# A change to a kernel

A Trainium2 kernel in raw Bass. Each change is traced through the code before it is run; then its result is given, and at the end why.

## The inputs

From the reference program:

~~~python
D_MODEL = 1024
BATCH = 1
SEQ = 256
DEPTH = 2
N_A_LAYERS = DEPTH // 2
N_B_LAYERS = DEPTH - N_A_LAYERS
LRU_WIDTH = 1280
LRU_BLOCK = 256
LRU_HEADS = LRU_WIDTH // LRU_BLOCK
CONV_WIDTH = 4
LRU_C = 8.0
N_HEADS = 8
N_KV_HEADS = 4
HEAD_DIM = 128
KV_GROUP = N_HEADS // N_KV_HEADS
MOBA_BLOCK = 256
MOBA_TOPK = 3
Q_CHUNK = 16
REL_BUCKETS = 32
REL_MAX_DIST = 128
D_FF = -(-8 * D_MODEL // (3 * 256)) * 256
RMS_EPS = 1e-6
NEG_INF = -1e30
N_META = 16
CHUNK = 128
PAD = CHUNK - N_META
EPS = 1e-6
CONV_A_WIDTH = D_MODEL
CONV_A_K = 3
SSD_HEAD_DIM = 64
SSD_HEADS = D_MODEL // SSD_HEAD_DIM
SSD_INNER = SSD_HEADS * SSD_HEAD_DIM
SSD_GROUPS = 4
SSD_STATE = 128
SSD_CONV_K = 4
SSD_CONV_DIM = SSD_INNER + 2 * SSD_GROUPS * SSD_STATE
RET_HEADS = 4
RET_QK_DIM = 256
RET_V_DIM = D_MODEL // RET_HEADS
RET_WIDTH = RET_HEADS * RET_V_DIM
ROPE_BASE = 10000.0
SB_HEADS = 8
SB_HEAD_DIM = D_MODEL // SB_HEADS
SB_WIDTH = SB_HEADS * SB_HEAD_DIM
N_BRANCH = 4
BRANCH_WIDTH = D_MODEL
def setup_inputs(seed=0):
    out = dict(first_inputs(seed))
    for name, value in second_inputs(seed + 1).items():
        if name != "x":
            out[name + "_2"] = value
    return out
def setup_inputs(seed=0):
    import zlib
    import numpy as np
    out = dict(_drawn_inputs(seed))
    spreads = {}
    factors = {'norm_mix': 4.208,
     'norm_ffn': 3.295,
     'lru_b_gates': 8.0,
     'kv_mod_b': 3.901,
     'kv_norm': 8.0,
     'ssd_conv_b_2': 2.855,
     'ssd_norm_2': 3.995,
     'norm_ffn_post_2': 3.164}
    for name, (base, spread) in spreads.items():
        noise = np.random.default_rng([zlib.crc32(name.encode()), seed]).standard_normal(out[name].shape)
        drawn = base * np.exp(spread * noise) if base else spread * noise
        out[name] = __import__('jax').numpy.asarray(drawn.astype(out[name].dtype))
    for name, factor in factors.items():
        out[name] = (out[name] * factor).astype(out[name].dtype)
    return out
~~~

## The kernel

This version passes the check below. Parts that the changes do not touch are left out, as marked.

~~~python
from collections import namedtuple
from contextlib import ExitStack
import numpy as np
import concourse.bass as bass
from concourse import mybir
F32 = mybir.dt.float32
F32R = mybir.dt.float32r
ALU = mybir.AluOpType
ACT = mybir.ActivationFunctionType
AX = mybir.AxisListType
P = 128
D = 1024
SEQ = 256
META = 16
TOK = META + SEQ
DT8 = D // P
LRU = 1280
LT = LRU // P
FF = 2816
FT = FF // P
EPS = 1e-6
BANKS = 4
NS = 8
HI_AHEAD = 6
# ... lines 25 to 51 left out
Chunk = namedtuple("Chunk", "g t part at kb final slot gen cut")
class Phase:
    def __init__(self, name, kind, n, rhs="H", parts=(8,), off=0, T=TOK, l=0, t0=0, norm=None, lead=1, mods=0,
                 raw=0, raw_of=None, raw_rhs=None, plain=False, quiet=0, late=0, spare=False):
        self.name, self.kind, self.n, self.parts, self.rhs = name, kind, n, parts, rhs
        self.off, self.T, self.l, self.t0, self.norm, self.lead, self.mods = off, T, l, t0, norm, lead, mods
        self.raw, self.raw_of, self.raw_rhs = raw, raw_of, raw_rhs
        self.plain, self.quiet, self.late = plain, quiet, late
        self.spare = spare or lead == 4 and (raw > 0 or name.startswith("mix_out"))
        self.lead_in = 2 if raw_of in SHIFT else 0
        pair = kind in ("glu", "cx", "merge", "merge_split", "rotate")
        self.units = n // 2 if pair else n
        self.count = {s: self.units for s in SIGNALS.get(kind, ())}
        if raw and kind in ("act", "vtok"):
            self.count["gated"] = raw
        if raw and kind == "glu":
            self.count["gated"] = self.count["joined"] = raw // 2
    def order(self):
        if self.kind in ("merge", "merge_split"):
            return [(t, 0) for t in (0, 2, 4, 6, 1, 3, 5, 7)] + \
                [(4 * i + j, 0) for i in range(2, self.n // 4) for j in (0, 2, 1, 3)]
        if len(self.parts) > 1:
            parts = range(len(self.parts))
            if self.kind == "resid":
                return [(t, q) for q in parts for t in range(4)] + [(t, q) for t in range(4, self.n) for q in parts]
            return [(4 * i + j, q) for i in range(self.n // 4) for q in parts for j in range(4)]
        return [(t, 0) for t in range(self.n)]
    def groups(self):
        if self.kind in ("merge", "merge_split"):
            return [[x] for x in self.seq[:4]] + [self.seq[4:6], self.seq[6:8]] + [[x] for x in self.seq[8:]]
        return [self.seq[:self.lead]] + [[x] for x in self.seq[self.lead:]]
# ... lines 83 to 88 stand in the diff
           "glu": ("high", "low"), "conv_gate": ("high", "low"), "merge_split": ("mixed", "high", "low"),
# ... lines 90 to 99 stand in the diff
          Phase("kv_v", "vtok", 4, mods=4, raw=4, raw_of="kv", raw_rhs="HX", plain=True, **seq),
          Phase("q", "act", 8, "Y", **seq),
          Phase("attn_out", "resid", 8, norm="ffn1", lead=4, **seq),
          Phase("ffn_up1", "glu", 44, lead=4, mods=8, raw=4, raw_of="ffn1", raw_rhs="RA", **seq),
          Phase("ffn_down1", "resid", 8, "F", (8, 8, 6), norm="pre0", **seq)]
    for l in range(2):
        tail = seq if l else {}
        ph += [Phase(f"a_cx{l}", "cx", 16, l=l, off=14 * l, T=TOK - 14 * l, lead=4, raw=16, raw_of=f"pre{l}", raw_rhs="RB"), Phase(f"a_b{l}", "conv_gate", 8, l=l, **tail),
               Phase(f"up_a{l}", "merge", 16, "HY", l=l, **tail),
               Phase(f"dt{l}", "dt", 1, parts=(1,), plain=True, l=l), Phase(f"s_x{l}", "conv_silu", 8, l=l),
               Phase(f"s_bc{l}", "conv_silu", 8, l=l, t0=8), Phase(f"s_z{l}", "act", 8, l=l, **tail),
               Phase(f"r_q{l}", "rotate", 8, l=l, **tail), Phase(f"r_k{l}", "rotate", 8, l=l),
               Phase(f"r_v{l}", "vtok", 8, l=l), Phase(f"up_b{l}", "merge", 16, "HB", l=l, **tail),
               Phase(f"r_g{l}", "act", 8, l=l, **tail),
               Phase(f"b_v{l}", "vtok", 8, l=l), Phase(f"b_kq{l}", "act", 16, l=l),
               Phase(f"up_c{l}", "merge", 16, "HR", l=l, **tail),
               Phase(f"up_d{l}", "merge_split", 16, "HY", l=l, **tail),
               Phase(f"mix_out{l}", "act", 8, "M", l=l, norm=f"post{l}", lead=4, **tail),
               Phase(f"ffn_up{2 + l}", "glu", 44, l=l, lead=4, raw=44, raw_of=f"fpre{l}", raw_rhs="H", **tail),
               Phase(f"ffn_down{2 + l}", "act", 8, "F", (8, 8, 6), l=l, norm=f"fpost{l}", **tail)]
    count = {s: 0 for s in ("mixed", "high", "low", "turned", "copied", "gated", "joined")}
    used, first, ring, g, cut = [0] * (BANKS + 2), 0, 0, 0, 0
    for p in ph:
# ... lines 123 to 126 left out
        tiles = list(dict.fromkeys(t for t, _ in p.order()))
        p.bank, p.use, p.slot = [0] * p.n, [0] * p.n, [0] * p.n
        for i, t in enumerate(tiles):
            p.slot[t] = (ring + i) % BANKS
            if p.spare and i in (2, 3):
                b = BANKS + i - 2
            else:
                b = (first + i - 2 * (p.spare and i > 3)) % BANKS
# ... lines 135 to 139 left out
        first = (first + p.n + p.n % 2 - 2 * p.spare) % BANKS
        p.seq = []
        for t, q in p.order():
            p.seq.append(Chunk(g, t, q, sum(p.parts[:q]), p.parts[q], q == len(p.parts) - 1, g % NS, g // NS, None if p.plain else cut))
            g, cut = g + 1, cut + (not p.plain)
        m = len(p.seq) - p.quiet
        if p.kind == "resid":
# ... lines 147 to 155 stand in the diff
        p.mod_tiles = []
        for n in p.mods_at:
            p.mod_tiles.append(list(range(at, at + n)))
            at += n
    assert at == MOD_TILES, at
    return ph
class Own:
# ... lines 163 to 167 left out
    def wait(self, ins=None, back=0):
        if ins is not None:
# ... lines 170 to 178 left out
def two_layer_pair(nc, a, out):
    ph = plan()
    by = {p.name: p for p in ph}
    ctx = ExitStack()
    with ctx:
        base = nc.sbuf_base + 31 & ~31
        top = [base]
        def place(name, shape, dt=F32, at=None):
            size = int(np.prod(shape[1:])) * 4
            if at is None:
                at = top[0]
                top[0] = at + (size + 31 & ~31)
            assert at + size <= nc.sbuf_usable_end, (name, at + size - nc.sbuf_usable_end)
# ... lines 192 to 200 left out
        Hh = place("h_hi", [P, DT8, TOK], F32R)
        Hl = place("h_lo", [P, DT8, TOK], F32R)
        HX = place("h_raw", [P, DT8, TOK], at=hx_at)
# ... lines 204 to 206 left out
        M = place("merged", [P, DT8, TOK])
        BT = place("bias_t", [P, 8, SEQ], at=m_at)
        M2 = place("lru_m2", [P, LT - 2, SEQ], at=m_at)
# ... lines 210 to 225 left out
        def tiles(name, shape, tile, dt=F32):
            return place(name, shape, dt, at=region + (int(tile * TOK) * 4 + 31 & ~31))
        Fh, Fl = tiles("f_hi", [P, FT, TOK], 0, F32R), tiles("f_lo", [P, FT, TOK], FT, F32R)
        RAh, RAl = tiles("ra_hi", [P, DT8, TOK], 28, F32R), tiles("ra_lo", [P, DT8, TOK], 36, F32R)
        RBh, RBl = tiles("rb_hi", [P, DT8, TOK], 48, F32R), tiles("rb_lo", [P, DT8, TOK], 56, F32R)
        R1, SUM1 = tiles("rstd_final", [P, SEQ], 44), tiles("sum1", [P, TOK], 45)
        META8, SUM2 = tiles("meta_scaled", [P, DT8, META], 46), tiles("sum2", [P, TOK], 47)
        MW8 = place("mod_raw_first", [P, MOD_FIRST, D], at=region)
        MW = tiles("mod_raw", [P, MOD_RING, D], 50)
# ... lines 235 to 240 stand in the diff
        AL, APT = tiles("a_logits", [P, 2, 384], 32), tiles("a_probs_t", [P, 2, 384], 35)
        U = tiles("u", [P, DT8, TOK + 2], 16)
        XS, BC, Z = tiles("s_xs", [P, 8, TOK], 16), tiles("s_bc", [P, 8 * TOK], 24), tiles("s_z", [P, 8, TOK], 32)
        XT = tiles("s_xdt", [P, 3, D], 40)
        CB = tiles("s_cb", [P, 4, PACK], 0)
        SE = tiles("s_decay", [P, 3, PACK], 6.4)
        SQ, SR = tiles("s_squares", [P, 2, TOK], 11.3), tiles("s_roots", [P, 2, TOK], 13.4)
        YBh, YBl = tiles("yb_hi", [P, DT8, TOK], 16, F32R), tiles("yb_lo", [P, DT8, TOK], 32, F32R)
        AB = tiles("acs_rows", [P, 8, TOK], 24)
        SD = tiles("s_dt", [16, 7, TOK], 6.4)
        RSQ, RRT = tiles("r_squares", [P, 8, TOK], 16), tiles("r_roots", [P, 4, TOK], 24)
        RQ, RK = tiles("r_q", [P, 8 * TOK], 51.3), tiles("r_k", [P, 8 * TOK], 59.3)
        RV, RG, RP = tiles("r_v", [P, 3, D], 40), tiles("r_g", [P, 8, TOK], 0), tiles("r_p", [P, 2, PACK], 8)
        YRh, YRl = tiles("yr_hi", [P, DT8, TOK], 32, F32R), place("yr_lo", [P, DT8, TOK], F32R, at=s8_at)
        BK, BV, BQ = tiles("b_k", [P, 8 * TOK], 16), tiles("b_v", [P, 3, D], 40), tiles("b_q", [P, 8 * TOK], 24)
        ZS, SA, SS, SW = (tiles(n, [P, 2, PACK], 51.5 + 3.25 * i) for i, n in enumerate(("b_z", "b_a", "b_s", "b_w")))
        SSh, SSl = tiles("b_s_hi", [P, 2, PACK], 64.5, F32R), tiles("b_s_lo", [P, 2, PACK], 51.5 + 3.25 * 2, F32R)
        ONESR, SUFR = tiles("ones_exact", [P, P], 67.75, F32R), tiles("suffix_exact", [P, P], 68.25, F32R)
        Mh, Ml = tiles("m_hi", [P, DT8, TOK], 16, F32R), tiles("m_lo", [P, DT8, TOK], 24, F32R)
# ... lines 260 to 268 left out
        sig = {s: sem(s) for s in ("mixed", "high", "low", "turned", "copied", "gated", "joined")}
# ... lines 270 to 275 left out
        squares_added, squares2 = sem("squares_added"), sem("squares2")
        scale_ready, raw_hi, raw_lo, root1_ready = sem("scale_ready"), sem("raw_hi"), sem("raw_lo"), sem("root1_ready")
        squares, sum_done, rstd_ready = sem("squares"), sem("sum_done"), sem("rstd_ready")
        scaled, h_hi, h_lo, x_new = sem("scaled"), sem("h_hi_ready"), sem("h_lo_ready"), sem("x_new")
# ... lines 280 to 286 stand in the diff
            "decay_exp", "decay_mix", "head_y", "y_taken", "y_gated", "y_squared", "y_sq", "y_sum", "y_rstd", "y32",
            "v_centered", "ret_s", "ret_p", "ret_y", "ret_copy", "sb_s", "sb_z", "sb_soft", "sb_strict", "sb_high", "sb_sp", "sb_r",
            "sb_logw", "sb_w", "sb_we", "sb_o")}
        stored, tapped, tail_clear, merged = sem("stored"), sem("tapped"), sem("tail_clear"), sem("merged")
        stat_no = {n: i for i, n in enumerate(["mix0", "ffn0", "kv", "ffn1", "pre0", "post0", "fpre0", "fpost0", "pre1",
                                               "post1", "fpre1", "fpost1"])}
        raw_first, low_first, at, low_at = {}, {}, 0, 0
        for n in ("ffn0", "kv", "ffn1", "pre0", "fpre0", "pre1", "fpre1"):
# ... lines 295 to 297 left out
                low_first[n] = low_at + (n in SHIFT or n == "pre0")
                low_at = low_first[n] + DT8
        split_no = {n: i for i, n in enumerate(["ffn0", "mix1", "ffn1", "pre0", "pre1"])}
        x_no = {n: i for i, n in enumerate(["post0", "fpost0", "post1", "fpost1"])}
# ... lines 302 to 308 stand in the diff
        incl = CS[:, CCOL["incl"]:CCOL["incl"] + PACK]
        strict = CS[:, CCOL["strict"]:CCOL["strict"] + PACK]
        cos, sin = (CS[:, CCOL[n]:CCOL[n] + TOK] for n in ("cos", "sin"))
        GS, SPL, SPT, SPW, SPL2, DTT, ATC, AMX, ASM, EAL, EPSC, EA, EPSQ, SHC, VM = \
# ... lines 313 to 321 left out
        chunks_all = [(p, x) for p in ph for x in p.seq]
        def make_low(eng, g):
            if g >= len(chunks_all):
                return
            x = chunks_all[g][1]
            if x.cut is None:
                return
            eng.wait_ge(hi_ready, x.cut + 1)
            eng.tensor_tensor(w_lo[:, x.slot, 0:x.kb * P], raw[:, x.slot, 0:x.kb * P],
                              w_hi[:, x.slot, 0:x.kb * P].bitcast(F32), ALU.subtract).then_inc(lo_ready, 1)
        block = ctx.enter_context(nc.Block())
        @block.sync
        def _(sp):
# ... lines 335 to 354 left out
            lead = by["lru_x"].lead
            for k in range(1, DT8):
                if k - 1 < lead:
# ... lines 358 to 360 left out
            mods_of = [m for p in ph for m in p.mod_tiles]
            for p, x in chunks_all:
                if x.g >= lead:
# ... lines 364 to 368 left out
                if p.name.startswith("s_bc") and x is p.seq[4]:
# ... lines 370 to 373 left out
                if p.name.startswith("r_q") and x is p.seq[7]:
                    sp.wait_ge(side["cb_done"], 4 * (p.l + 1))
                    sp.dma_start(AB[:, :, :], acs_rows[p.l][8:16].unsqueeze(0).to_broadcast([P, 8, TOK])).then_inc(side["acs_high"], 16)
                if p.name == "lru_y" and x is p.seq[0]:
                    sp.wait_ge(side["bias_edge"], 1)
                    sp.wait_ge(side["bias_row"], 8)
                    sp.dma_start(bias_rows.rearrange("h p n -> p h n"), RW[:, :, :]).then_inc(side["bias_out"], 16)
                if p.name == "ffn_up0" and x is p.seq[12]:
# ... lines 382 to 384 left out
                if p.name == "ffn_up0" and x is p.seq[20]:
                    sp.wait_ge(side["bias_out"], 16)
                    sp.wait_ge(side["lru_y32"], LT)
# ... lines 388 to 403 left out
        def _(pe):
# ... lines 405 to 415 left out
            def plain(ps, x, wcol, rhs, k, off, n, first, last):
                return pe.matmul(ps, raw[:, x.slot, wcol * P:(wcol + 1) * P], rhs[0][:, k, off:off + n], start=first, stop=last)
            def weights(x):
                if x.cut is None:
                    pe.wait_ge(raw_ready[x.slot], 16 * (x.gen + 1))
                else:
                    pe.wait_ge(lo_ready, x.cut + 1)
            def step_logits(p):
                x = p.seq[0]
# ... lines 425 to 431 left out
            def gates(p, x):
# ... lines 433 to 435 left out
                if t % 2 == 0:
                    pe.wait_ge(sig["mixed"], by["lru_x"].base["mixed"] + t + 2)
                for g in range(2):
                    for k in range(2):
                        last = plain(bank[s][:, g * SEQ:(g + 1) * SEQ], x, 2 * g + k, rhs_of["XC"],
                                     2 * (t // 2) + k, 0, SEQ, k == 0, k == 1)
                last.then_inc(chunk_done, 1)
            def lead_group(xs, before):
                last_step = DT8 - 1
                for k in range(DT8):
# ... lines 446 to 448 left out
                    for i, x in enumerate(xs):
                        if i > k:
                            continue
                        ps = bank[by["lru_x"].bank[x.t]][:, 0:SEQ]
                        if i == k or k == 0:
                            weights(x)
                        for j in range(0 if i == k else k, k + 1):
                            last = plain(ps, x, j, rhs_of["HX"], j, META, SEQ, j == 0, j == last_step)
                        if k == last_step:
                            last.then_inc(chunk_done, 1)
            def group(p, xs, ready, seen, beside=None):
                for x in xs:
# ... lines 461 to 467 stand in the diff
                        beside[k]()
                    for x in xs:
                        if k >= x.kb:
                            continue
                        raw = x.t < p.raw
                        if raw:
                            if k + 1 > seen[1]:
                                seen[1] = k + 1
                                if p.plain:
# ... lines 477 to 479 left out
                        elif ready is not None and (not merge or x.t % 2) and x.at + k + 1 > seen[0]:
# ... lines 481 to 484 left out
                        product = plain if p.plain else three
# ... lines 486 to 489 left out
            def raw_group(p, xs, seen, beside):
# ... lines 491 to 494 left out
                for at, (k, some) in enumerate(steps):
                    if beside is not None and at in beside:
# ... lines 497 to 501 left out
                    for x in some:
# ... lines 503 to 506 left out
                        if p.plain:
                            last = plain(ps, x, k, rhs, k, off, n, k == 0, k == DT8 - 1)
# ... lines 509 to 512 left out
                    if p.plain:
# ... lines 514 to 550 left out
            def attention():
                def scores(h):
                    if h >= 2:
                        pe.wait_ge(side["att_p"], h - 1)
                    else:
                        pe.wait_ge(sig["copied"], by["kv_v"].end["copied"] + h + 1)
# ... lines 557 to 574 left out
                def head(i):
                    if 2 <= i <= 9:
                        turn_probs(i - 2)
                    if i < 8:
                        pe.wait_ge(bank_free[by["q"].bank[i]], by["q"].use[i] + 1)
# ... lines 580 to 597 left out
            def state_space(l):
# ... lines 599 to 605 left out
                def turn_x(m):
                    if m == 0:
                        pe.wait_ge(side["dt_cols"], l + 1)
                        pe.wait_ge(sig["high"], by[f"s_x{l}"].end["high"])
# ... lines 610 to 616 left out
                def group_scores(g):
                    if g == 0:
                        pe.wait_ge(sig["high"], by[f"s_bc{l}"].end["high"])
# ... lines 620 to 655 left out
            def retention(l):
                pe.wait_ge(sig["mixed"], by[f"r_k{l}"].end["mixed"])
                def scores(h):
                    if h >= 2:
                        pe.wait_ge(side["ret_p"], 4 * l + h - 1)
                    else:
                        pe.wait_ge(sig["copied"], by[f"r_v{l}"].end["copied"] + h + 1)
# ... lines 663 to 686 left out
            def stick_breaking(l):
                p = by[f"b_kq{l}"]
                def scores(h):
# ... lines 690 to 693 left out
                    else:
                        pe.wait_ge(sig["copied"], by[f"b_v{l}"].end["copied"] + h + 1)
# ... lines 696 to 723 left out
            def run(name, ready=None, beside=None, inside=None, last_turn=None):
                p = by[name]
                seen = [0, 0]
                keep_busy(IDLE.get(name, 0))
                for i, xs in enumerate(p.groups()):
                    if p.kind == "gates":
                        gates(p, xs[0])
                    elif p.kind == "dt":
                        step_logits(p)
                    else:
                        first = i == 0 and p.raw and p.kind != "vtok"
                        early = first and p.raw_of in scale_no
                        if early:
                            inside = {9: lambda: sum_up(p.raw_of, p.T if p.raw_of in SHIFT else SEQ)}
                        if first:
                            raw_group(p, xs, seen, inside)
                        elif i == 0 and name == "lru_x":
                            lead_group(xs, inside)
                        else:
                            group(p, xs, ready, seen, inside if i == 0 else None)
                        if first and not early:
                            sum_up(p.raw_of, TOK if p.kind == "cx" else p.T)
                    if i == 1 and last_turn:
                        turn(by[last_turn], by[last_turn].n - 1)
                    if i == 0 and last_turn:
                        turn(by[last_turn], by[last_turn].n - 2)
                    for x in xs:
                        if beside is not None:
                            beside(x.t)
                        if p.kind == "vtok" and x.t > 1:
                            turn(p, x.t - 2)
                if p.norm in x_no:
                    sum_up(p.norm, p.T)
# ... lines 757 to 764 left out
            def lows(name):
                return sig["low"], by[name].base["low"]
# ... lines 767 to 794 left out
            last.then_inc(sum_done, 1)
            for h in range(3, 6):
                bias(h)
            warm(6)
# ... lines 799 to 805 stand in the diff
            pe.wait_ge(loaded["consts"], 16)
            run("kv_v")
            pe.wait_ge(sig["gated"], by["kv_k"].end["gated"])
            attention()
# ... lines 810 to 826 left out
        def _(act):
            own = Own(act, act_own)
            table_set = [None]
            def make_high(g):
                if g >= len(chunks_all):
                    return
                x = chunks_all[g][1]
                if x.cut is None:
                    return
                act.wait_ge(raw_ready[x.slot], 16 * (x.gen + 1))
                act.copy(w_hi[:, x.slot, 0:x.kb * P], raw[:, x.slot, 0:x.kb * P]).then_inc(hi_ready, 1)
            post_weight = {"post": "norm_mix_post", "fpost": "norm_ffn_post"}
            acts = {"kv_k": (AK, ACT.Copy, 1.0), "q": (AQ, ACT.Copy, 1.0)}
            for l in range(2):
                acts |= {f"s_z{l}": (Z, ACT.Silu, 1.0), f"r_g{l}": (RG, ACT.Silu, 1.0), f"mix_out{l}": (M, ACT.Copy, 1.0),
                         f"ffn_down{2 + l}": (M, ACT.Copy, 1.0)}
# ... lines 843 to 845 left out
                act.activation(flat(dst, t, 0, p.T), CO[:, o, 0:p.T], ACT.Silu).then_inc(sig["high"], 1)
            def tile(p, x):
                t, s, o = x.t, p.bank[x.t], p.slot[x.t]
                done, free = x.g + 1, p.use[x.t] + 1
# ... lines 850 to 858 stand in the diff
                    act.wait_ge(chunk_done, done)
                    if t >= BANKS:
                        act.wait_ge(sig["mixed"], p.base["mixed"] + t - BANKS + 1)
                    act.copy(CI[:, o, 3:3 + p.T], bank[s][:, 0:p.T])
                    act.activation(CO[:, o, 0:p.T], bank[s][:, 0:p.T], ACT.Identity, bias=col(PV, PCOL["lru_conv_b"] + t),
                                   scale=col(PV, PCOL["lru_conv_w"] + 3 * LT + t)).then_inc(bank_free[s], 1)
                    return
                if p.kind == "conv_silu":
                    act.wait_ge(chunk_done, done)
                    act.copy(CI[:, o, 3:3 + p.T], bank[s][:, 0:p.T]).then_inc(bank_free[s], 1)
# ... lines 869 to 873 left out
                    cut()
# ... lines 875 to 884 left out
                elif p.kind == "vtok":
                    if t == 0 and p.name.startswith("r_v"):
                        act.wait_ge(sig["mixed"], by[f"r_k{p.l}"].end["mixed"])
# ... lines 888 to 891 left out
                    act.copy(CO[:, o, 0:p.T], bank[s][:, 0:p.T]).then_inc(bank_free[s], 1)
# ... lines 893 to 896 left out
                elif p.kind == "act":
# ... lines 898 to 903 left out
                    off = p.off if dst is M or dst is Z or dst is RG else 0
                    if p.norm:
                        act.activation(flat(S8, t, off, p.T), bank[s][:, 0:p.T], ACT.Square).then_inc(squares, 1)
                    if p.norm:
                        func, scale = ACT.Identity, col(PV, PCOL[post_weight[p.norm[:-1]]] + 8 * p.l + t)
                    act.activation(flat(dst, to, off, p.T), bank[s][:, 0:p.T], func, scale=scale)\
                        .then_inc(bank_free[s], 1)
                if p.norm in x_no and t == p.n - 1:
                    return
                if p.kind == "cx":
                    cut()
                    return
                if p.kind == "glu" and t < p.raw:
                    if t % 2 == 0:
# ... lines 918 to 920 left out
                        cut()
                    else:
                        cut()
                        act.wait_ge(sig["joined"], p.base["joined"] + t // 2 + 1)
                        act.copy(flat(Fh, t // 2, p.off, p.T), CO[:, p.slot[t] - 1, 0:p.T]).then_inc(sig["high"], 1)
# ... lines 926 to 928 left out
                if p.kind in ("glu", "merge", "merge_split") and t % 2 == 0:
                    func = {"glu": ACT.Silu}.get(p.kind, ACT.Sigmoid)
# ... lines 931 to 933 left out
                    if p.name.startswith("up_a") and t == 0:
                        act.wait_ge(sig["low"], by[f"a_b{p.l}"].end["low"])
                    act.activation(CI[:, c, 3:3 + p.T], bank[s][:, 0:p.T], func).then_inc(bank_free[s], 1)
                if p.kind in ("glu", "merge", "merge_split") and t % 2:
                    q = t // 2
                    cut()
                    act.wait_ge(bank_free[s], free)
                    if p.kind == "glu":
                        act.copy(flat(Fh, q, p.off, p.T), CO[:, c, 0:p.T]).then_inc(sig["high"], 1)
                    if p.kind == "merge_split":
                        act.wait_ge(sig["mixed"], p.base["mixed"] + q + 1)
                        act.copy(flat(Mh, q, p.off, p.T), CO[:, c, 0:p.T]).then_inc(sig["high"], 1)
                    return
                if p.kind == "conv_gate":
                    act.wait_ge(chunk_done, done)
                    cut()
                    act.wait_ge(bank_free[s], free)
                    act.copy(flat(Yh, t, p.off, p.T), CI[:, o, 3:3 + p.T]).then_inc(sig["high"], 1)
                    return
                if p.kind == "dt":
# ... lines 954 to 956 left out
                    cut()
                    act.activation(SM[0:16, EA + p.l:EA + p.l + 1], SM[0:16, EAL + 2 * p.l + 1:EAL + 2 * p.l + 2], ACT.Exp)
                    return
                if p.kind == "gates":
# ... lines 961 to 965 left out
                    act.activation(S8[:, t % 8, 0:SEQ], bank[s][:, SEQ:], ACT.Sigmoid, bias=PV[:, c + LT:c + LT + 1])\
                        .then_inc(bank_free[s], 1)
                    cut()
# ... lines 969 to 972 left out
                if p.kind == "resid":
                    if t < DT8 - 1:
                        cut()
                    for k in RAW_AT.get(t, ()):
                        raw_high(p.norm, k, META, SEQ)
                    act.wait_ge(bank_free[s], free)
                    if t == DT8 - 1:
                        raw_high(p.norm, t, META, SEQ)
                    act.activation(S8[:, t, META:], X[:, t, META:], ACT.Square).then_inc(squares, 1)
                    if p.norm == "pre0":
                        act.activation(M[:, t, META:], X[:, t, META:], ACT.Square,
                                       scale=col(PV, PCOL["final_norm"] + t)).then_inc(squares2, 1)
                    if t == DT8 - 1:
                        cut()
                    return
                cut()
            def raw_meta():
                act.wait_ge(scale_ready, scale_no["pre0"] + 1)
                act.activation(M[:, :, 0:META], X[:, :, 0:META], ACT.Square).then_inc(squares2, 1)
                act.copy(RBh[:, :, 0:META], META8[:, :, :]).then_inc(raw_hi, 1)
            def raw_high(name, k, off, n):
                hi = rhs_of[raw_buf[name]][0]
                if k == 0 and name in SHIFT:
                    act.wait_ge(scale_ready, scale_no[name] + 1)
                    c = SHIFT[name]
                    act.copy(hi[:, :, META - 2:META], MOD[:, c:c + 8].unsqueeze(2).to_broadcast([P, DT8, 2]))\
# ... lines 999 to 1001 left out
            tables = {"glu": "silu_and_others", "conv_silu": "silu_and_others", "merge": "sigmoid_and_others",
                      "merge_split": "sigmoid_and_others", "gates": "sigmoid_and_others"}
# ... lines 1004 to 1009 left out
            def run(name, beside=None):
                p = by[name]
                if p.norm:
                    log_exp()
                if p.kind in tables:
                    table(tables[p.kind])
                elif p.name in acts and acts[p.name][1] is ACT.Silu:
                    table("silu_and_others")
                for x in p.seq:
                    tile(p, x)
                    if beside is not None:
                        beside(x.t)
# ... lines 1022 to 1035 left out
            def high_h(name, k, off, n, dst):
                act.wait_ge(scaled, 8 * split_no[name] + k + 1)
                if name not in SHIFT:
                    act.copy(dst[:, k, off:off + n], S8[:, k, off:off + n]).then_inc(h_hi, 1)
# ... lines 1040 to 1042 left out
            def new_x(name, raw, off, n):
# ... lines 1044 to 1047 left out
                make_high(by[raw_before[raw]].seq[-1].g + HI_AHEAD)
            def softplus_exp(z, u, no):
                log_exp()
                if no > 1:
                    d = by[f"dt{no - 2}"]
# ... lines 1053 to 1058 left out
            def recurrence_beside(name):
                def decay(t):
                    if t == 0:
                        act.wait_ge(side["gate_in"], LT)
# ... lines 1063 to 1068 left out
                    if t:
                        input_factor(t - 1)
                for t in range(LT):
                    decay(t)
# ... lines 1073 to 1082 stand in the diff
                own.wait(act.activation(m, m, ACT.Ln, bias=SM[:, EPSC + 1:EPSC + 2]))
                act.activation(m, m, ACT.Exp, scale=0.5).then_inc(side["gate_sqrt"], 1)
            def attention():
                log_exp()
# ... lines 1087 to 1094 left out
                def take_probs(h):
# ... lines 1096 to 1098 left out
                    act.copy(APT[:, h % 2, :], B[2][:, 0:384]).then_inc(side["att_pt"], 1)
                def head(i):
# ... lines 1101 to 1104 left out
                    if i >= 3:
                        act.wait_ge(side["att_o"], i - 2)
                        act.copy(Hh[:, i - 3, META:], B[3][:, 0:SEQ]).then_inc(side["side_hi"], 1)
# ... lines 1108 to 1144 left out
            def halves(before, hi, t):
                for k in (t, t + 1):
                    act.wait_ge(side["y32"], before + k + 1)
                    act.copy(hi[:, k, :], S8[:, k, :]).then_inc(side["side_hi"], 1)
            def retention(l):
                def take(h):
                    for t in (2 * h, 2 * h + 1):
                        act.wait_ge(side["ret_y"], 8 * l + t + 1)
                        act.copy(S8[:, t, :], B[2 + t % 2][:, 0:TOK])
# ... lines 1154 to 1162 left out
            def stick_breaking(l):
                log_exp()
                if l == 0:
                    act.copy(ONESR[:, :], ONES[:, :])
                    act.copy(SUFR[:, :], suffix)
                def soft(h):
# ... lines 1169 to 1172 left out
                    act.copy(ZS[:, b, :], B[b][:, 0:PACK])
# ... lines 1174 to 1177 left out
                def head(i):
                    if i < 8:
                        soft(i)
                        act.wait_ge(side["sb_strict"], 8 * l + i + 1)
                        act.copy(SSh[:, i % 2, :], SS[:, i % 2, :]).then_inc(side["sb_high"], 1)
# ... lines 1183 to 1185 left out
                    if i >= 2:
                        act.wait_ge(side["sb_o"], 8 * l + i - 1)
                        act.copy(Yh[:, i - 2, :], B[3][:, 0:TOK]).then_inc(side["side_hi"], 1)
# ... lines 1189 to 1197 left out
            def bias_row(h):
                act.wait_ge(side["bias_sum"], h + 1)
                act.copy(RW[:, h, 0:SEQ], bias_bank[h % 3][:, 0:SEQ]).then_inc(side["bias_row"], 1)
# ... lines 1201 to 1207 left out
            softplus_exp(SM[:, SPT:SPT + LT], SM[:, SPW:SPW + 10], 1)
            for k in range(DT8):
                act.wait_ge(side["x_norm"], k + 1)
                act.wait_ge(side["x_shift"], k + 1)
                act.activation(HX[:, k, META:], S8[:, k, META:], ACT.Identity, bias=col(MOD, MIX0 + k), scale=col(SM, GS + k))\
                    .then_inc(side["x_in"], 1)
                for h in BIAS_AT.get(k, ()):
                    bias_row(h)
            softplus_log(SM[:, SPW + 20:SPW + 30], SM[:, SPW + 10:SPW + 20], 1)
            run("lru_x")
# ... lines 1218 to 1224 stand in the diff
                high_h("ffn0", k, META, SEQ, Hh)
            run("ffn_up0")
            run("ffn_down0")
            root("kv", SEQ)
            for k in range(6):
                high_h("mix1", k, META, SEQ, Yh)
            run("kv_k")
            for k in range(6, DT8):
                high_h("mix1", k, META, SEQ, Yh)
# ... lines 1234 to 1237 left out
            for k in range(DT8):
                high_h("ffn1", k, META, SEQ, Hh)
# ... lines 1240 to 1242 left out
            for l in range(2):
# ... lines 1244 to 1248 left out
                run(f"a_cx{l}", beside=lambda t: high_h(f"pre{l}", t - 4, 0, TOK, Hh) if 4 <= t < 12 else None)
# ... lines 1250 to 1270 left out
            for k in range(6):
                act.wait_ge(side["x_sum"], k // 2 + 1)
                act.copy(X[:, k, META:], B[1 + k // 2][:, k % 2 * SEQ:(k % 2 + 1) * SEQ]).then_inc(side["x_out"], 1)
        @block.vector
        def _(dve):
            own = Own(dve, vec_own)
            tt, ts, stt = dve.tensor_tensor, dve.tensor_scalar, dve.scalar_tensor_tensor
            def low(dst, src, high):
                return tt(dst, src, high.bitcast(F32), ALU.subtract)
# ... lines 1280 to 1292 left out
                c = slice(DT8 * j, DT8 * (j + n))
                own.wait(tt(MOD[:, c], MACC[:, c], MOD[:, c], ALU.add))
            resid_gate = {"lru_out": 16, "ffn_down0": 40, "attn_out": 80, "ffn_down1": 104}
            def tile(p, x, mods):
# ... lines 1297 to 1303 stand in the diff
                if not x.final:
                    cut()
                    return
                if t < p.raw:
                    out_of_root(p, x)
                if p.kind == "conv_split":
                    cut()
                    dve.wait_ge(bank_free[s], p.use[t] + 1)
                    for j in range(3):
                        ins = stt(XC[:, t, :] if j == 2 else CO[:, o, 0:T], CI[:, o, j:j + T],
                                  col(PV, PCOL["lru_conv_w"] + LT * j + t), CO[:, o, 0:T], ALU.mult, ALU.add)
# ... lines 1315 to 1318 left out
                if p.name == "lru_y":
                    dve.wait_ge(chunk_done, done)
                    dve.tensor_copy(YB[:, t, :], bank[s][:, 0:T]).then_inc(bank_free[s], 1)
                if p.kind == "conv_silu":
# ... lines 1323 to 1331 left out
                    cut()
                    return
                if p.kind == "vtok":
                    cut()
# ... lines 1336 to 1338 left out
                if p.kind == "resid":
                    if t == p.n - 1 and len(p.parts) > 1:
                        raw_low(p.norm, t - 1, META, SEQ)
# ... lines 1342 to 1345 left out
                    if t < p.n - 1:
                        for k in RAW_AT.get(t, ()):
                            raw_low(p.norm, k, META, SEQ)
                q = t // 2
                c4 = q % BANKS if p.kind in ("merge", "merge_split") else p.slot[t - t % 2]
                if p.kind in ("glu", "merge", "merge_split") and t % 2 and t >= p.raw:
# ... lines 1352 to 1354 left out
                    if p.name in ("up_a0", "up_a1"):
                        dst = flat(M, q, p.off, T)
# ... lines 1357 to 1359 left out
                    if p.kind in ("merge", "merge_split") and not p.name.startswith("up_a"):
                        dve.wait_ge(bank_free[s], p.use[t] + 1)
                        m = flat(M, q, p.off, T)
# ... lines 1363 to 1366 left out
                if p.kind == "conv_gate":
# ... lines 1368 to 1374 left out
                    cut()
                    dve.wait_ge(sig["high"], p.base["high"] + t + 1)
                    low(flat(Yl, t, p.off, T), CI[:, o, 3:3 + T], flat(Yh, t, p.off, T)).then_inc(sig["low"], 1)
# ... lines 1378 to 1398 left out
                if p.kind == "gates" and t % 2:
                    dve.wait_ge(bank_free[s], p.use[t] + 1)
                    for u in (t - 1, t):
                        tt(XC[:, u, :], XC[:, u, :], S8[:, u % 8, 0:SEQ], ALU.mult).then_inc(side["gate_in"], 1)
                if p.norm and t == p.n - 1:
                    if p.kind == "resid":
                        if len(p.parts) == 1:
                            make_low(dve, x.g - 1 + LO_AHEAD)
                            raw_low(p.norm, t - 1, META, SEQ)
                            add_squares(p, t - 2)
                        raw_low(p.norm, t, META, SEQ)
                    add_squares(p, t - 1)
                    add_squares(p, t)
                    cut()
                    return
                if p.kind == "resid" and len(p.parts) == 1 and t == p.n - 2:
# ... lines 1415 to 1418 left out
                if p.kind in ("glu", "merge_split") and t % 2:
                    dve.wait_ge(sig["high"], p.base["high"] + q + 1)
                    h, l_ = (Fh, Fl) if p.kind == "glu" else (Mh, Ml)
                    low(flat(l_, q, p.off, T), CO[:, c4, 0:T], flat(h, q, p.off, T)).then_inc(sig["low"], 1)
            def add_squares(p, t):
# ... lines 1424 to 1426 left out
                dve.wait_ge(squares, 8 * stat_no[p.norm] + t + 1)
# ... lines 1428 to 1440 left out
            def raw_meta():
# ... lines 1442 to 1447 left out
                low(RBl[:, :, 0:META], META8[:, :, :], RBh[:, :, 0:META]).then_inc(raw_lo, 1)
# ... lines 1449 to 1490 left out
            def take_values(p, t):
# ... lines 1492 to 1498 left out
                if V is RV and t % 2:
# ... lines 1500 to 1505 left out
            def run(name, beside=None, ahead=None, last_turn=None):
                p = by[name]
                if p.spare and p.name not in ("ffn_up0", "ffn_up1"):
                    make_low(dve, p.seq[0].g + LO_AHEAD)
                for x, mods in zip(p.seq, p.mod_tiles):
                    if ahead is not None:
                        ahead(x.t)
                    tile(p, x, mods)
                    if last_turn and x is p.seq[0]:
                        take_values(by[last_turn], by[last_turn].n - 2)
                    if last_turn and x is p.seq[1]:
                        take_values(by[last_turn], by[last_turn].n - 1)
                    if beside is not None:
                        beside(x.t)
            def h_tile(name, k, off, n, hi=Hh, lo=Hl):
# ... lines 1521 to 1526 left out
            def low_h(name, k, off, n, hi, lo):
# ... lines 1528 to 1532 left out
                else:
                    low(lo[:, k, 0:off + n], S8[:, k, 0:off + n], hi[:, k, 0:off + n]).then_inc(h_lo, 1)
# ... lines 1535 to 1537 left out
            def new_x(name, raw, off, n):
                S = [S8[:, k, off:off + n] for k in range(DT8)]
                even, odd = SUM1[:, 0:n], SUM2[:, 0:n]
                def square(total, before, k, done=None):
                    dve.wait_ge(squares, 8 * stat_no[raw] + k + 1)
                    ins = tt(total, before, S[k], ALU.add)
                    if done is not None:
# ... lines 1545 to 1548 left out
                for k in range(DT8):
                    own.wait(tt(S[k], M[:, k, off:off + n], RSTD[:, 0:n], ALU.mult))
# ... lines 1551 to 1569 left out
            def taken(name):
                for s in range(BANKS):
                    dve.wait_ge(bank_free[s], by[name].bank_end[s])
# ... lines 1573 to 1586 left out
            def recurrence_beside(name):
                def decay(t):
                    m = M2[:, t, :] if t < 8 else CO[:, t - 8, 0:SEQ]
                    dve.wait_ge(side["gate_a"], t + 1)
                    stt(m, S8[:, t % 8, 0:SEQ], 1.0, m, ALU.add, ALU.mult).then_inc(side["gate_m2"], 1)
                    if t:
                        scan(t - 1)
# ... lines 1594 to 1606 stand in the diff
                dve.wait_ge(side["gate_sqrt"], t + 1)
                m = M2[:, t, :] if t < 8 else CO[:, t - 8, 0:SEQ]
                own.wait(tt(XC[:, t, :], XC[:, t, :], m, ALU.mult))
                own.wait(dve.tensor_tensor_scan(XC[:, t, :], LA[:, t, :], XC[:, t, :], 0.0, ALU.mult, ALU.add))
            def attention():
# ... lines 1612 to 1630 left out
                def head(i):
# ... lines 1632 to 1635 left out
                    if i >= 3:
                        h = i - 3
                        dve.wait_ge(side["side_hi"], h + 1)
                        low(Hl[:, h, META:], B[3][:, 0:SEQ], Hh[:, h, META:]).then_inc(side["side_lo"], 1)
# ... lines 1640 to 1733 left out
            def low_side(before, t, hi, lo):
                dve.wait_ge(side["side_hi"], before + t + 1)
                low(lo[:, t, :], S8[:, t, :], hi[:, t, :]).then_inc(side["side_lo"], 1)
# ... lines 1737 to 1774 left out
            def stick_breaking(l):
                def head(i):
# ... lines 1777 to 1793 left out
                    if i >= 2:
                        h = i - 2
                        dve.wait_ge(side["side_hi"], 24 + 24 * l + h + 1)
                        low(Yl[:, h, :], B[3][:, 0:TOK], Yh[:, h, :]).then_inc(side["side_lo"], 1)
                    if i < 8:
                        dve.wait_ge(side["sb_high"], n8 + 1)
                        low(SSl[:, b, :], SS[:, b, :], SSh[:, b, :]).then_inc(side["sb_sp"], 1)
# ... lines 1801 to 1813 left out
            ts(SM[:, SPT:SPT + LT], PV[:, c:c + LT], -1.0, None, ALU.mult).then_inc(const_ready, 1)
# ... lines 1815 to 1845 left out
            own.wait(ts(SM[:, SPT:SPT + LT], SM[:, DTT + 16:DTT + 16 + LT], 8.0, None, ALU.mult))
# ... lines 1847 to 1885 left out
            for l in range(2):
# ... lines 1887 to 1890 left out
                for s in range(BANKS):
                    dve.wait_ge(bank_free[s], by[f"a_cx{l}"].bank_end[s])
# ... lines 1893 to 1952 left out
def layout(i):
# ... lines 1954 to 1984 left out
    for l in range(2):
# ... lines 1986 to 1990 left out
        rq, rk, rv, rg, bq, bk, bv, gates = (take(n) for n in (D,) * 7 + (4 * D,))
# ... lines 1992 to 2016 left out
~~~

## The check

Each version is built for the chip and then run in the instruction-level simulator with its race detector on. The run must end, and the outputs must be finite and agree with the reference within bounds. A version can fail by a data race, a semaphore race, a deadlock, NaN or inf, wrong values, a read of memory that it has not written, or a refusal by the build. The simulator fills memory that was never written with NaN and refuses most reads of bytes that still belong to an earlier tile.

## Change 1, to the kernel above

~~~diff
--- before.py
+++ after.py
@@ -83,6 +83,7 @@
 MIX0 = 0
 BIAS_AT = {1: (3, 4, 5), 2: (6,), 3: (7,)}
 SHIFT = {"ffn0": 24, "kv": 48, "mix1": 64, "ffn1": 88}
+GATED_AT = {7: range(4), 8: range(4, 8), 9: (8, 9)}
 R_V_HEADS = {0: 16, 1: 17, 5: 19, 6: 20}
 RAW_AT = {t: (t - 1,) for t in range(1, DT8)}
 SIGNALS = {"conv_split": ("mixed",), "conv_silu": ("mixed", "high"), "vtok": ("turned", "copied"),
@@ -90,10 +91,10 @@
            "rotate": ("mixed",)}
 def plan():
     seq = dict(off=META, T=SEQ)
-    ph = [Phase("lru_x", "conv_split", 10, "HX", lead=6, spare=True, mods=4, plain=True, quiet=6, **seq),
-          Phase("lru_gates", "gates", 10, "XC", (4,), mods=6, plain=True, **seq),
+    ph = [Phase("lru_x", "conv_split", 10, "HX", lead=6, spare=True, mods=6, plain=True, quiet=6, **seq),
+          Phase("lru_gates", "gates", 10, "XC", (4,), mods=8, plain=True, **seq),
           Phase("lru_y", "act", 10, "HX", mods=8, plain=True, **seq),
-          Phase("lru_out", "resid", 8, "XC", (5, 5), norm="ffn0", mods=8, plain=True, **seq),
+          Phase("lru_out", "resid", 8, "XG", (5, 5), norm="ffn0", mods=4, **seq),
           Phase("ffn_up0", "glu", 44, lead=4, mods=36, quiet=8, raw=4, raw_of="ffn0", raw_rhs="RA", **seq),
           Phase("ffn_down0", "resid", 8, "F", (8, 8, 6), norm="kv", mods=18, late=4, **seq),
           Phase("kv_k", "act", 4, lead=4, raw=4, raw_of="kv", raw_rhs="HX", plain=True, **seq),
@@ -147,9 +148,9 @@
             m = [x.g for x in p.seq if x.t == 6][-1] - p.seq[0].g
         p.mods_at = [0] * p.quiet + [(i + 1) * p.mods // m - i * p.mods // m if i < m else 0 for i in range(len(p.seq) - p.quiet)]
         if p.name == "lru_out":
-            p.mods_at = [2, 2, 1, 1] + [0] * 5 + [1, 0, 1] + [0] * (len(p.seq) - 12)
+            p.mods_at = [1, 1] + [0] * 7 + [1, 0, 1] + [0] * (len(p.seq) - 12)
             assert sum(p.mods_at) == p.mods
-    assert sum(sum(p.mods_at) for p in ph[:3]) + 6 >= 3 * DT8
+    assert sum(sum(p.mods_at) for p in ph[:3]) + 2 >= 3 * DT8
     at = MOD_FIRST
     for p in ph:
         p.mods_at[-1] += p.late
@@ -235,6 +236,7 @@
         CBC = place("silu_c", [P, D], at=region + (50 * TOK * 4 + 31 & ~31) + MOD_RING * D * 4)
         XC, YB = tiles("xc", [P, LT, SEQ], 0), tiles("y_branch", [P, LT, SEQ], 10)
         LA = tiles("lru_a", [P, LT, SEQ], 40)
+        XGh, XGl = tiles("xc_hi", [P, LT, SEQ], 10, F32R), tiles("xc_lo", [P, LT, SEQ], 0, F32R)
         Yh, Yl = tiles("y_hi", [P, DT8, TOK], 0, F32R), tiles("y_lo", [P, DT8, TOK], 8, F32R)
         AK, AQ = tiles("a_k", [P, 4, SEQ], 16), tiles("a_q", [P, 8, SEQ], 20)
         AV = tiles("a_v", [P, 2, 512], 28)
@@ -280,7 +282,7 @@
         sp_u, sp_w, sp_ln = sem("sp_u"), sem("sp_w"), sem("sp_ln")
         side = {n: sem(n) for n in (
             "c_wide", "x_norm", "x_in", "x_shift", "x_part", "x_sum", "x_out", "gate_tanh", "gate_in", "gate_a", "gate_m2", "gate_sqrt",
-            "lru_gelu", "lru_y32",
+            "lru_gelu", "lru_y32", "xc_hi", "xc_lo",
             "bias_cols", "bias_edge", "bias_sum", "bias_row", "bias_out", "att_s", "att_max", "att_exp", "att_p", "att_t", "att_pt",
             "att_o", "side_hi", "side_lo",
             "dt_first", "dt_acs", "acs_out", "acs_low", "acs_high", "dt_turned", "dt_cols", "x_turned", "x_scaled", "cb_done", "cb_masked", "rows_clear",
@@ -302,7 +304,7 @@
         scale_no = {n: i for i, n in enumerate(["ffn0", "kv", "ffn1", "pre0"])}
         raw_before = {"fpre0": "mix_out0", "pre1": "ffn_down2", "fpre1": "mix_out1"}
         raw_buf = {p.raw_of: p.raw_rhs for p in ph if p.raw}
-        rhs_of = {"H": (Hh, Hl), "XC": (XC,), "HX": (HX,), "F": (Fh, Fl), "Y": (Yh, Yl), "M": (Mh, Ml),
+        rhs_of = {"H": (Hh, Hl), "XC": (XC,), "XG": (XGh, XGl), "HX": (HX,), "F": (Fh, Fl), "Y": (Yh, Yl), "M": (Mh, Ml),
                   "RA": (RAh, RAl), "RB": (RBh, RBl), "B": (YBh, YBl), "R": (YRh, YRl)}
         ident = CS[:, CCOL["ident"]:CCOL["ident"] + P]
         suffix = CS[:, CCOL["suffix"]:CCOL["suffix"] + P]
@@ -461,7 +463,7 @@
                     weights(x)
                     if x.part == 0:
                         pe.wait_ge(bank_free[p.bank[x.t]], p.use[x.t])
-                off = 0 if p.rhs == "XC" else p.off
+                off = 0 if p.rhs == "XG" else p.off
                 merge = p.kind in ("merge", "merge_split")
                 for k in range(max(x.kb for x in xs)):
                     if beside is not None and k in beside:
@@ -799,7 +801,7 @@
             run("lru_x", (side["x_in"], 0), inside={k: lambda k=k: before_step(k) for k in (2, 3, 4)})
             run("lru_gates")
             run("lru_y", (side["x_in"], 0))
-            run("lru_out", (side["lru_y32"], 0))
+            run("lru_out", (side["xc_lo"], 0))
             run("ffn_up0", split("ffn0"))
             run("ffn_down0", lows("ffn_up0"))
             run("kv_k")
@@ -850,9 +852,6 @@
                 def cut():
                     make_high(x.g + HI_AHEAD)
                 if not x.final:
-                    cut()
-                    return
-                if p.name == "lru_y":
                     cut()
                     return
                 if p.kind == "conv_split":
@@ -1073,10 +1072,14 @@
                 input_factor(LT - 1)
                 table("gelu_apprx_tanh_and_others")
                 p = by[name]
+                act.wait_ge(side["bias_out"], 16)
                 for t in range(LT):
                     act.wait_ge(bank_free[p.bank[t]], p.use[t] + 1)
                     act.activation(YB[:, t, :], YB[:, t, :], ACT.Gelu_apprx_tanh).then_inc(side["lru_gelu"], 1)
-                run(name)
+                    for k in GATED_AT.get(t, ()):
+                        act.wait_ge(side["lru_y32"], k + 1)
+                        act.copy(XGh[:, k, :], XC[:, k, :]).then_inc(side["xc_hi"], 1)
+                    make_high(p.seq[t].g + HI_AHEAD)
             def input_factor(t):
                 act.wait_ge(side["gate_m2"], t + 1)
                 m = M2[:, t, :] if t < 8 else CO[:, t - 8, 0:SEQ]
@@ -1218,7 +1221,6 @@
             run("lru_gates")
             log_exp()
             recurrence_beside("lru_y")
-            act.wait_ge(side["bias_out"], 16)
             run("lru_out")
             root("ffn0", SEQ)
             for k in range(DT8):
@@ -1297,7 +1299,7 @@
                 t, s, o = x.t, p.bank[x.t], p.slot[x.t]
                 done, T = x.g + 1, p.T
                 def cut():
-                    if not (p.spare and x is p.seq[0]):
+                    if not (p.spare and x is p.seq[0]) and p.name != "lru_y":
                         make_low(dve, x.g + LO_AHEAD)
                     for m in mods:
                         mod_tile(m)
@@ -1594,13 +1596,23 @@
                 def gated(t):
                     dve.wait_ge(side["lru_gelu"], t + 1)
                     tt(XC[:, t, :], XC[:, t, :], YB[:, t, :], ALU.mult).then_inc(side["lru_y32"], 1)
+                def gated_low(t):
+                    dve.wait_ge(side["xc_hi"], t + 1)
+                    low(XGl[:, t, :], XC[:, t, :], XGh[:, t, :]).then_inc(side["xc_lo"], 1)
                 def beside(c):
                     for t in {0: (0, 1), 1: (2,), 2: (3, 4), 3: (5,), 4: (6, 7), 5: (8,), 6: (9,)}.get(c, ()):
                         decay(t)
                     if c == 6:
                         scan(LT - 1)
-                    for t in {7: range(4), 8: range(4, 8), 9: (8, 9)}.get(c, ()):
+                    for t in GATED_AT.get(c, ()):
                         gated(t)
+                    for t in GATED_AT.get(c - 1, ()):
+                        gated_low(t)
+                    for i in {7: (0, 1), 8: (2, 3), 9: (4,)}.get(c, ()):
+                        make_low(dve, by["lru_out"].seq[i].g)
+                    if c == LT - 1:
+                        for t in GATED_AT[c]:
+                            gated_low(t)
                 dve.wait_ge(side["gate_in"], LT)
                 run(name, beside=beside)
             def scan(t):
~~~

### Trace

1. The diff, hunk by hunk.
- New table GATED_AT {7: 0..3, 8: 4..7, 9: 8,9}.
- `plan`: mods 4/6/8/8 become 6/8/8/4. `lru_out` loses `plain=True` and takes rhs "XG".
- `mods_at` of `lru_out` becomes `[1, 1] + [0]*7 + [1, 0, 1]`, and the assert constant goes from 6 to 2.
- XGh is placed at tile 10 and XGl at tile 0, both F32R.
- Semaphores `xc_hi` and `xc_lo` are new, and `rhs_of` gains "XG".
- PE `group`: `off = 0` for "XG". PE `run("lru_out")` waits on `xc_lo`.
- ACT: the `lru_y` branch is removed from `tile`. The gelu loop waits for `bias_out`, makes XGh and calls `make_high`. The later `bias_out` wait is removed.
- DVE: `cut` skips `make_low` in `lru_y`. `gated_low` and five explicit `make_low` calls are added to `beside`.

2. Plan arithmetic. Mods total 4+6+8+8=26 before and 6+8+8+4=26 after, so `at == MOD_TILES` is unaffected. The new `mods_at` of `lru_out` sums to 1+1+1+1=4, and its length is 2+7+3+4=16 chunks (8 tiles times 2 parts). The assert gives 6+8+8+2=24 >= 24. For `lru_x`, 6 mods over 4 chunks give 1,2,1,2. Do the columns complete with the 24th mod still arrive in time? That mod is consumed at `lru_out` index 1. `order()` puts (0..3, part 0) first, so the first final chunk is index 4. Later mods stay at indices 9 and 11. Closed.

3. Cut numbering. `lru_x`, `lru_gates` and `lru_y` have cut None, so `lru_out` takes cuts 0..15. Call the first `lru_y` chunk G, so `lru_out` starts at G+10. ACT calls `make_high(p.seq[t].g + 6)` for t=0..9, reaching G+6..G+15. The first four return on cut None, and t=4..9 make cuts 0..5. `lru_out` index 0 then makes G+16, cut 6. No gap and no duplicate.

4. DVE low halves. Cuts 0,1 are made at c=7, cuts 2,3 at c=8 and cut 4 at c=9. `lru_out` index 0 then calls `make_low(x.g + LO_AHEAD)`. The value of LO_AHEAD is on a left-out line; five explicit chunks fit a value of 5. Any other value would skip or repeat a cut, but nothing printed indicates one. `lru_out` has lead 1, so it is not spare and its first chunk is not skipped. `lru_y` is wholly replaced, while its `cut` still runs the mods.

5. Are w_hi and w_lo slots free when written? The earlier chunks were plain and read `raw` directly, so cuts 0..7 hit slots no matmul has read as w_hi or w_lo. Later ones wait on `raw_ready` with the new gen; the wait in front of that DMA is left out, but multi-part `ffn_down0` uses the same path with the same depth. Could the bias rows RW share bytes with w_hi? RW's placement is left out. `act.wait_ge(side["bias_out"], 16)` now stands before the first real `make_high`, so an ACT write there follows the DMA. DVE's w_lo write waits for `hi_ready`, which follows the same wait.

6. Can that earlier `bias_out` wait deadlock? SP issues the DMA at `lru_y` seq[0], after `bias_row` >= 8. ACT does those rows in its prologue through `bias_row(h)`. Besides `bias_row` and `bias_edge`, SP needs only slots released by chunks up to G-8 and mods consumed in gates, none of which depends on gelu. Closed.

7. Aliasing. XC and XGl are both [P,10,256] at tile 0, and YB and XGh are both at tile 10, so index k covers identical bytes. Ten tiles of 256 columns span 9.41 tiles of 272, so the two ranges are disjoint. For k:
- DVE `gated(k)` reads XC[k] and YB[k], writes XC[k], increments `lru_y32`.
- ACT waits `lru_y32 >= k+1`, reads XC[k], writes XGh[k] over YB[k], increments `xc_hi`.
- DVE waits `xc_hi >= k+1`, reads XC[k] and XGh[k], writes XGl[k] over XC[k], increments `xc_lo`.
DVE's read of its own `gated` result is therefore ordered through ACT, which matters because the Trainium skill's VectorE page says the DRAIN does not make a same-engine read-after-write safe. ACT's gelu write of YB[k] and its XGh[k] write are ordered through `lru_gelu` and `lru_y32`. The subtraction is element for element in place at the same address, with no shifted overlap.

8. Could a scan still need XC after XGl replaces it? `scan(LT - 1)` runs at c=6, and the first `gated` is at c=7. PE's gate reads of XC ended earlier: DVE overwrote XC after `gate_in`. Closed.

9. Handshake trace.
- c=7: DVE has copied tile 7. `gated(0..3)` needs `lru_gelu` >= 4. `make_low` of cuts 0,1 needs ACT at t=4,5. ACT needs bank_free of tiles up to 5 for those, already given.
- ACT t=7: gelu 7, then `lru_y32` >= 4 (given), XGh 0..3, `make_high` cut 3.
- c=8: `gated(4..7)` needs gelu 8, issued before ACT's t=7 waits. `gated_low(0..3)` needs `xc_hi` 4. Cuts 2,3 come from t=6,7.
- ACT t=8: tile 8 is copied, `lru_y32` >= 8, XGh 4..7, cut 4.
- c=9: `gated(8,9)` needs gelu 10, `gated_low(4..7)` needs `xc_hi` 8, cut 4 is from t=8. `gated_low(8,9)` needs `xc_hi` 10, which ACT gives at t=9 after `lru_y32` >= 10.
No cycle.

10. Does `make_high` stall on raw data that SP cannot load? Cut 3 is G+13, whose slot was last used by G+5, already complete. SP also has to pass the mods ahead of these loads, counted from zero: up to 18 ahead of G+11 and up to 20 ahead of G+13. `lru_y` mods per tile are 0,1,1,1,1,0,1,1,1,1, so 14+6=20 are consumed at tile 7 and 21 at tile 8, before each `beside`. Cut 1 is needed at c=7 and lies behind mod 18, whose ring predecessor is 18-R: R=3 needs 16 consumed, which holds. Cut 3 at c=8 lies behind mod 20: R=3 needs 18, which holds. MOD_RING is on a left-out line. A ring of 3 or more is not at risk.

11. PE. `group` waits `xc_lo >= x.at + k + 1`; this covers XGh too, since DVE waited for `xc_hi` first. `off` is 0 for the 256-column XG; gates use their own function with offset 0; `lru_y` keeps `p.off`. `three` gets (XGh, XGl), both F32R, with w_hi and w_lo. Its body is left out, but it already serves multi-part `ffn_down0`. The weight wait becomes `lo_ready >= cut+1`.

12. Longer life of tile 10..19. Who writes there during `lru_out`? RAh starts at 28, RAl at 36, SUM1 at 45 and the mod ring at 50. Fh writes follow `ffn_up0` chunks, behind the `lru_out` matmuls, which complete in program order on TensorE. Nothing overlaps.

13. Legality. ACT copies F32 SBUF to F32R SBUF, DVE subtracts two SBUF operands from partition 0 in one quadrant, and SBUF use does not grow. Two semaphores are added; the total cannot be formed here.

14. Forecast. No fault follows from the printed lines. The riskiest new access is XGl written over XC while ACT may still read XC; `dve.wait_ge(side["xc_hi"], t + 1)` closes it. What remains rests on LO_AHEAD, MOD_RING and RW's placement. A pass is expected.

Verdict before the run: it passes the check (chance of passing: 84 in 100).

### Result

The version passed the check.

## Why change 1 passed

A near version failed with a data race:

~~~text
RaceCondition: Single-core race (core 0)
READ(xc_hi_91) without proper synchronization with prior op WRITE(ra_lo_78) which is DVE instruction #201, but this READ is only synchronized with DVE instructions through #197.
Prior Instruction I-24523 : DVE TensorTensor wait:S[raw_hi]>=1 out=[dt.float32r@ra_lo_78_set+14:[[2176, 128], [272, 8], [1, 2]]] in=[dt.float32@mod_72_set+24:[[112, 128], [1, 8], [0, 2]], dt.float32@ra_hi_77_set+14:[[2176, 128], [272, 8], [1, 2]]] op=AluOpType.subtract  update:S[raw_lo]++1
[cut]
~~~

From that version to this one:

~~~diff
--- before.py
+++ after.py
@@ -237,5 +237,5 @@
         XC, YB = tiles("xc", [P, LT, SEQ], 0), tiles("y_branch", [P, LT, SEQ], 10)
         LA = tiles("lru_a", [P, LT, SEQ], 40)
-        XGh, XGl = tiles("xc_hi", [P, LT, SEQ], 40, F32R), tiles("xc_lo", [P, LT, SEQ], 10, F32R)
+        XGh, XGl = tiles("xc_hi", [P, LT, SEQ], 10, F32R), tiles("xc_lo", [P, LT, SEQ], 0, F32R)
         Yh, Yl = tiles("y_hi", [P, DT8, TOK], 0, F32R), tiles("y_lo", [P, DT8, TOK], 8, F32R)
         AK, AQ = tiles("a_k", [P, 4, SEQ], 16), tiles("a_q", [P, 8, SEQ], 20)
~~~

The place most easily broken is where the split XC lives while `lru_out` runs. DVE and ACT already fill RA for `ffn0` during `lru_out` (`raw_low(p.norm, k, META, SEQ)`, `raw_high(p.norm, k, META, SEQ)`), while PE still reads XG for later chunks. PE's wait on `xc_lo` orders XG's writers, not these RA writers.

The protection is `XGh, XGl = tiles("xc_hi", [P, LT, SEQ], 10, F32R), tiles("xc_lo", [P, LT, SEQ], 0, F32R)`. Each span is 2560/272 = 9.41 tiles, so XG ends at about 19.4, below RAh at 28 and RAl at 36 to 44.

The near version put `xc_hi` at 40, reaching 49.4 and covering RAl's last four tiles. The message names exactly that: DVE writes columns 14 and 15 of all eight `ra_lo` tiles after `raw_hi` >= 1, and a read of `xc_hi` (likely a `lru_out` matmul on PE) is synchronized only through #197, not #201.

The new placement instead reuses the bytes of XC and YB, which the chain `lru_y32`, `xc_hi`, `xc_lo` orders index by index. The rule, from the message and the code: two names in this region need disjoint ranges or, where one instruction writes bytes that another accesses, a wait or an explicit drain that orders the two.

On a chip. No chip run of this version is shown, and a pass in the simulator leaves that open.

The trace in hindsight. The forecast was right. Step 12 decided it: it asked who writes during `lru_out` and set RAh at 28 and RAl at 36 against XG's tiles. Step 7 supplied the 9.41-tile span and the index-by-index handoff; step 9's counts recount correctly. Step 14 ranked XGl over XC as riskiest; the near run shows the overlap with RA as an actual failure.

Step 4 guessed LO_AHEAD as 5, step 10 conditioned on MOD_RING, and step 5 left RW's placement and the slot-release wait open. Step 11 leaned on the unseen body of `three`. The pass settles these doubts for the simulator only, without giving the constants' values.

To carry over. When a matmul operand moves to a new buffer in a shared region, compute its span in bytes or tiles and compare it with every buffer written while that phase is still reading, including the next phase's early writes such as the RA split during `lru_out`.
